# A change to a kernel

A Trainium2 kernel in raw Bass. Each change is traced through the code before it is run; then its result is given, and at the end why.

## The inputs

From the reference program:

~~~python
D_MODEL = 1024
BATCH = 1
SEQ = 512
DEPTH = 1
MEM_LEN = 256
CONV_W = 512
CONV_WIDTH = 3
ATT_HEADS = 8
ATT_DH = 64
ATT_W = ATT_HEADS * ATT_DH
MOBA_BLOCK = 256
MOBA_TOPK = 3
Q_CHUNK = 16
MEM_HEADS = 4
MEM_DH = 128
MEM_W = MEM_HEADS * MEM_DH
NUM_BUCKETS = 32
MAX_EXACT = NUM_BUCKETS // 2
MAX_DISTANCE = 1024
D_FF = 2816
FFN_CONV_WIDTH = 3
N_BRANCHES = 3
RMS_EPS = 1e-6
NEG = -1e30
IN_SPLITS = [CONV_W, CONV_W, CONV_W, ATT_W, ATT_W, ATT_W, MEM_W, D_MODEL, D_MODEL, D_MODEL]
IN_COLS = sum(IN_SPLITS)
IN_OFFSETS = list(np.cumsum(IN_SPLITS)[:-1])
HG_HEADS = 4
HG_DK = 128
HG_DV = 128
HG_WIDTH = HG_HEADS * HG_DV
SA_HEADS = 4
SA_DH = 64
SA_WIDTH = SA_HEADS * SA_DH
MEM_DH_2 = 64
MEM_WIDTH = MEM_HEADS * MEM_DH_2
MIX_WIDTH = HG_WIDTH + SA_WIDTH + MEM_WIDTH
IDX_HEADS = 8
IDX_DH = 64
TOPK_MAX = 256
N_MEM = 256
D_FF_2 = -(-8 * D_MODEL // (3 * 256)) * 256
CHUNK = 64
Q_BLOCK = 128
EPS = 1e-6
IN_WIDTH = sum(IN_SIZES)
f32 = jnp.float32
def setup_inputs(seed=0):
    out = dict(first_inputs(seed))
    for name, value in second_inputs(seed + 1).items():
        if name != "x":
            out[name + "_2"] = value
    return out
def setup_inputs(seed=0):
    import zlib
    import numpy as np
    out = dict(_drawn_inputs(seed))
    spreads = {}
    factors = {'g_mem': 7.573,
     'b_gate': 8.0,
     'ffn_conv_b': 5.857,
     'norm_mix_2': 6.531,
     'norm_mem_2': 41.967,
     'norm_ffn_2': 16.492,
     'hg_out_gain_2': 21.643,
     'sa_q_gain_2': 141.559,
     'sa_k_gain_2': 97.483,
     'mem_q_gain_2': 37.76,
     'mem_k_gain_2': 46.289}
    for name, (base, spread) in spreads.items():
        noise = np.random.default_rng([zlib.crc32(name.encode()), seed]).standard_normal(out[name].shape)
        drawn = base * np.exp(spread * noise) if base else spread * noise
        out[name] = __import__('jax').numpy.asarray(drawn.astype(out[name].dtype))
    for name, factor in factors.items():
        out[name] = (out[name] * factor).astype(out[name].dtype)
    return out
~~~

## The kernel

This version passes the check below. Parts that the changes do not touch are left out, as marked.

~~~python
import math
from contextlib import ExitStack
import numpy as np
import concourse.bass as bass
from concourse import mybir
F32 = mybir.dt.float32
F32R = mybir.dt.float32r
U8 = mybir.dt.uint8
ACT = mybir.ActivationFunctionType
ALU = mybir.AluOpType
AX = mybir.AxisListType
P = 128
D = 1024
KT = D // P
S = 512
TT = S // P
M = 256
MT = M // P
SLOT = 2048
COLS = SLOT // KT
DFF = 2816
FT = DFF // P
HEADS, DH = 8, 64
MHEADS, MDH = 4, 128
NB, NB_EXACT, NB_DIST = 32, 16, 1024
HG, HDK = 4, 128
SAH = 4
IDXH = 8
# ... lines 29 to 33 left out
VEC = {}
# ... lines 35 to 47 left out
FIRST = {}
_at = 0
for _name, _n in LOADS:
    FIRST[_name] = _at
# ... lines 52 to 66 left out
LEVEL_LOADS = ("sq", "sk", "mq", "sv")
# ... lines 68 to 82 left out
IW_SCALE = IDXH ** -0.5 * 64 ** -0.5
# ... lines 84 to 94 left out
class Slot:
    def __init__(self, bank, before, ready, load, per=0, ready_per=0):
        self.bank, self.before, self.ready, self.load = bank, before, ready, load
        self.per, self.ready_per = per, ready_per
def plan_banks():
    used, told = [0] * 8, [0] * 8
    slot = {}
    def use(key, bank, load=None):
        if load is None:
            told[bank] += 1
        slot[key] = Slot(bank, used[bank], told[bank] if load is None else load + 1, load)
        used[bank] += 1
    def tiles(name, n, banks=(0, 1, 2, 3), first=None, per=1):
        for t in range(n):
            last = first is not None and t % per == per - 1
            use((name, t), banks[t % len(banks)], first + t // per if last else None)
    def together(name, first):
        for t in range(4):
            use((name, t), (4, 5, 2, 3)[t], {1: first, 3: first + 1}.get(t))
    def loop(name, banks, times, ends, loads):
        own = [b for c, b in enumerate(banks) if c not in ends]
        for c, b in enumerate(banks):
            if c in ends:
                slot[name, c] = Slot(b, used[b] + banks[:c].count(b), ends[c] + 1, ends[c], banks.count(b), loads)
            else:
                earlier = [x for e, x in enumerate(banks[:c]) if e not in ends].count(b)
                slot[name, c] = Slot(b, used[b] + banks[:c].count(b), told[b] + earlier + 1, None, banks.count(b),
# ... lines 122 to 126 left out
    def norm(k):
        use(("sum", k), 7)
        use(("spread", k), 7)
    def attention(kind, n):
        for s in range(n):
            w = UNIT0[kind] + s
            if kind == "mem_2":
                use(("S", w), S_BANKS_2[(s // 2 if s < SAH * TT else s + 1) % 3])
            else:
                use(("S", w), S_BANKS[s % 4] if kind == "mem" else S_BANKS[s % 3])
            use(("T", w), T_BANK)
            use(("O", w), O_BANK_2 if kind == "att" and s // 2 % 2 else O_BANK)
    tiles("mem_k", 4, first=0, per=2)
    tiles("mem_v", 4, (4, 5, 2, 3), first=2, per=2)
    use(("spread", "mem"), 6)
    tiles("qm", 4, first=FIRST["qm"], per=2)
    use(("spread", "x"), 6)
    tiles("bias", 2, (4, 5))
    attention("mem", MHEADS * TT)
    tiles("v", 8, (2, 3), first=FIRST["v"], per=4)
    tiles("turn_mem", 4)
    tiles("q", 4, first=FIRST["q"], per=2)
    tiles("k", 4, first=FIRST["k"], per=2)
    attention("att", HEADS * TT)
    tiles("cc", 4, (2, 3), first=FIRST["cc"], per=2)
    tiles("cv", 4, (2, 3), first=FIRST["cv"], per=2)
    tiles("cb", 4, (2, 3), first=FIRST["cb"], per=2)
    tiles("turn_att", 4)
    loop("branch", [0, 1, 2, 3, 4, 5, 6, 7] * 2, 3,
         {c: FIRST["branch"] + m for m, c in enumerate((1, 3, 7, 9, 11, 15))}, 6)
    tiles("w_out", KT, first=FIRST["w_out"], per=2)
    norm("mix")
    use(("mem_k2", 0), 6, FIRST["mem_k2"])
    together("up_first", FIRST["up"])
    norm("ffn")
    tiles("up_second", 4, first=FIRST["up"] + 2, per=2)
    loop("up", [0, 1, 2, 3], FT // 2 - 2, {1: FIRST["up"] + 4, 3: FIRST["up"] + 5}, 2)
    loop("down", [0, 1, 2, 3], 2, {1: FIRST["down"] + 2, 3: FIRST["down"] + 5}, 6)
    norm("down")
# ... lines 166 to 172 stand in the diff
    for w in range(len(IDX)):
        use(("idx", w), 4 + w % 4)
    tiles("hf", 4, first=FIRST["hf"], per=2)
    tiles("hq", 4, first=FIRST["hq"], per=2)
    for t in range(16):
        use((LEVEL_LOADS[t // 4], t % 4), t % 3, FIRST["sq"] + t // 4 if t % 4 == 3 else None)
    for name in TURNS.values():
        tiles(name, 2, (3,))
    tiles("self", HG, (4, 5, 6, 7))
    for lv in range(LEVELS):
        tiles(("level", lv), 2, (4 + 2 * (lv % 2), 5 + 2 * (lv % 2)))
    attention("mem_2", 2 * SAH * TT)
    tiles("hi", 8, (2, 3), first=FIRST["hi"], per=4)
    tiles("hg", 8, (2, 3), first=FIRST["hg"], per=4)
    tiles("turn_kd", TT - 1, (TAIL_BANK,))
    tiles("state", TT - 1, (TAIL_BANK,))
    tiles("o_hg", TT, (TAIL_BANK,))
    tiles("turn_mix", KT)
    tiles("w_out_2", KT, (4, 5, 0, 1), first=FIRST["w_out_2"], per=2)
# ... lines 192 to 195 left out
    return slot
class Chain:
    def __init__(self, engine, sem):
        self.engine, self.sem, self.n, self.add = engine, sem, 0, 0
# ... lines 200 to 209 left out
def build(nc, A, out):
    slot = plan_banks()
    ctx = ExitStack()
    with ctx:
# ... lines 214 to 218 left out
        h_hi = at("h_hi", 16 * K, [KT, S], F32R)
        h_lo = at("h_lo", 32 * K, [KT, S], F32R)
# ... lines 221 to 230 left out
        ident = at("ident", small + 2816, [P])
        ones = at("ones", small + 3328, [P])
        st = at("st", small + 3840, [6, 16])
# ... lines 234 to 236 left out
        rms = at("rms", AR + 96 * K, [S])
# ... lines 238 to 277 left out
        g_tok = [at("g_tok0", AR + 64 * K, [TT, COLS]), at("g_tok1", AR + 26 * K, [TT, COLS])]
# ... lines 279 to 285 left out
        iw = at("iw", AR + 31 * K + 512, [TT, IDXH])
# ... lines 287 to 289 left out
        ik = [at(f"ik{s}", AR + (40 + 2 * s) * K, [S]) for s in range(2)]
        relu = [at(f"relu{s}", AR + (44 + 2 * s) * K, [S]) for s in range(2)]
        iwT = at("iwT", AR + 16 * K, [S])
# ... lines 293 to 307 left out
        th = [at(f"th{s}", AR + (24 + s) * K, [COLS]) for s in range(2)]
# ... lines 309 to 315 left out
        bank = [ctx.enter_context(nc.psum_tensor(f"bank{b}", [P, 512], F32)) for b in range(8)]
        def sem(name):
            return ctx.enter_context(nc.semaphore(name))
# ... lines 319 to 323 left out
        bank_free = [sem(f"bank_free{b}") for b in range(8)]
# ... lines 325 to 348 left out
        act_gate = sem("act_gate")
        prod = sem("prod")
        a_up = sem("a_up")
        a_down = sem("a_down")
        relu_used = sem("relu_used")
        heads_sq = sem("heads_sq")
        heads_ms = sem("heads_ms")
        heads_norm = sem("heads_norm")
        log_in, log_ready, log_used = sem("log_in"), sem("log_ready"), sem("log_used")
        hq_ready = sem("hq_ready")
        rms_col = sem("rms_col")
        up_ready, low_ready, z_ready, prefix_ready = sem("up_ready"), sem("low_ready"), sem("z_ready"), sem("prefix_ready")
        suffix_ready, kk_ready = sem("suffix_ready"), sem("kk_ready")
# ... lines 362 to 367 stand in the diff
        def vcol(name, j):
            return vec[:, VEC[name] + j:VEC[name] + j + 1]
        def turn(key, i=None):
            return slot[key].before if i is None else slot[key].before + slot[key].per * i
        def completion(key, i=None):
            s_ = slot[key]
            value = s_.ready if i is None else s_.ready + s_.ready_per * i
            return (bank_ready[s_.bank] if s_.load is None else w_used), value
        def scores(w):
            unit, _, _, keys = UNITS[w]
            return slice(w % 2 * M, (w % 2 + 1) * M) if unit == "mem_2" else slice(0, keys)
        def values(w, width):
            return slice(w % 2 * width, (w % 2 + 1) * width) if w >= UNIT0["att"] else slice(0, width)
        def B(key):
            return bank[slot[key].bank]
        @block.sync
        def _(sp):
# ... lines 385 to 408 left out
            def lead_piece(c):
                piece = slice(PIECES[c], PIECES[c + 1])
                sp.dma_start(lead[:, piece, :, :], A["lead"][:, piece, :, :]).then_inc(lead_in[c], 16)
            def x_half(c):
                half = slice(c * KT // 2, (c + 1) * KT // 2)
# ... lines 414 to 420 left out
            sp.dma_start(ident[:, :], A["ident"]).then_inc(const_in, 16)
# ... lines 422 to 431 left out
            sp.wait_ge(bank_free[slot["bias", 1].bank], turn(("bias", 1)) + 1)
# ... lines 433 to 446 left out
            stream(FIRST["down"] + 2, FIRST["idx"] + 1)
# ... lines 448 to 450 left out
            stream(FIRST["idx"] + 1, NLOADS)
            for j in range(KT):
                sp.wait_ge(bank_free[j % 4], turn(("down_2", j % 4), j // 4) + 1)
# ... lines 454 to 456 left out
        def _(pool):
# ... lines 458 to 461 left out
            pool.wait_ge(bank_free[O_BANK], turn(("O", UNIT0["att"] - 1)) + 1)
# ... lines 463 to 471 left out
            pool.wait_ge(bank_free[slot["spread", "x_2"].bank], turn(("spread", "x_2")) + 1)
# ... lines 473 to 478 left out
            pool.wait_ge(*completion(("turn_km", 1)))
# ... lines 480 to 485 left out
        def _(act):
            link = Chain(act, act_step)
            n = {"sq": 0, "heads": 0, "x": 0}
            def ready(key, i=None):
                act.wait_ge(*completion(key, i))
            def frees(key, ins):
                ins.then_inc(bank_free[slot[key].bank], 1)
            def round_w(m, i=None, per=0):
# ... lines 494 to 502 left out
                nc.scalar.activation(w_hi[PLACE[m]][:, :], raw[m % 2][:, :], ACT.Copy).then_inc(hi_ready, 1)
# ... lines 504 to 508 left out
            def root(width, sem_in, value):
                act.wait_ge(sem_in, value)
                nc.scalar.activation(st[:, 1, 0:width], st[:, 0, 0:width], ACT.Sqrt).then_inc(root_ready, 1)
            def norm_root(name, tokens):
                root(tokens // P, bank_free[7], turn(("sum", name)) + 1)
            def raised(hi, src, gain, j):
                nc.scalar.activation(hi, src, ACT.Copy, scale=vcol(gain, j)).then_inc(rounded, 1)
# ... lines 516 to 519 left out
            def tokens_out(name, dst, first=0, count=TT):
                for t in range(first, first + count):
                    ready((name, t))
                    frees((name, t), nc.scalar.activation(dst(t), B((name, t))[:, 0:COLS], ACT.Copy,
                                                          scale=st[:, 5, t % TT:t % TT + 1]))
            def turned(name, tiles, dst, scale=1.0):
                for j in tiles:
                    ready((name, j))
                    nc.scalar.activation(dst(j), B((name, j))[:, :], ACT.Copy, scale=scale).then_inc(rounded, 1)
            def attention(kind, count, between=None):
                rb, tb = (row, pT) if kind in ("mem", "att") else (row_2, pT_2)
                for s in range(count + LAG):
# ... lines 532 to 540 left out
                    if s < count:
# ... lines 542 to 552 left out
                        scale = MDH ** -0.5 if kind == "mem" else 1.0
                        if kind == "mem_2":
                            scale = q_root[:, int(unit == "mem_2"), 0, SAH * i + h:SAH * i + h + 1]
# ... lines 556 to 564 left out
            def wait_own(key):
                act.wait_ge(bank_free[slot[key].bank], turn(key) + 1)
# ... lines 567 to 569 left out
            for c in range(3):
                act.wait_ge(lead_in[c], 16)
                piece = slice(PIECES[c], PIECES[c + 1])
                nc.scalar.activation(w_hi[0][:, :].rearrange("p (k c) -> p k c", k=KT)[:, piece, :], lead[:, piece, 1, :],
                                     ACT.Copy).then_inc(hi_ready if c == 2 else hi_piece, 1)
# ... lines 575 to 597 left out
            act.wait_ge(rms_col, 1)
            for m in range(2):
                for t in (2 * m, 2 * m + 1):
                    ready(("mem_v", t))
                    frees(("mem_v", t), nc.scalar.activation(mv[:, t % 2, m * COLS:(m + 1) * COLS],
                                                             B(("mem_v", t))[:, 0:COLS], ACT.Copy,
                                                             scale=st[:, 5, 8 + t % 2:9 + t % 2]))
# ... lines 605 to 628 left out
            for t in range(4):
                wait_own(("cb", t))
                nc.scalar.activation(br_hi[:, t, :], cy[:, t, :], ACT.Copy).then_inc(rounded, 1)
            def merged_hi(j):
                act.wait_ge(merge_add, 4 + 16 + j + 1)
                nc.scalar.activation(br_hi[:, j, :], merged[:, j, :], ACT.Copy).then_inc(rounded, 1)
            def gates(i, last=False):
                for half in range(2):
                    for m in range(3):
                        round_w(FIRST["branch"] + 3 * half + m + 1, i, 6)
                        for t in range(2 * m, 2 * m + 2) if m < 2 else ():
                            c = 8 * half + t
                            act.wait_ge(bank_free[slot["branch", c].bank], turn(("branch", c), i) + 1)
# ... lines 642 to 652 left out
            for m in range(4):
# ... lines 654 to 656 left out
                for j in (2 * m, 2 * m + 1):
# ... lines 658 to 661 left out
                    frees(("w_out", j), nc.scalar.activation(mixed[:, j, :], B(("w_out", j))[:, :], ACT.Copy))
# ... lines 663 to 666 left out
            def next_input(gain, j):
                n["x"] += 1
                act.wait_ge(x_ready, n["x"])
                raised(h_hi[:, j, :], x[:, j, :], gain, j)
# ... lines 671 to 678 left out
            keep_rms("ffn", rms)
            def up_turn(name, it, i=None):
                for m in range(2):
# ... lines 682 to 685 left out
                    for c in (2 * m, 2 * m + 1):
                        key = (name, c)
                        act.wait_ge(bank_free[slot[key].bank], turn(key, i) + 1)
# ... lines 689 to 691 left out
                        nc.scalar.activation(y[c][:, :], tap[c % 2][:, :], ACT.Identity,
                                             bias=vec[:, bass.ds(j + VEC["ffn_conv_b"], 1)],
                                             scale=vec[:, bass.ds(j + (VEC["ffn_conv_w"] + 2 * 2 * FT), 1)]
# ... lines 695 to 699 left out
                for c in range(2):
                    act.wait_ge(prod, 2 * it + (c + 1))
                    nc.scalar.activation(a_hi[:, bass.ds(1024 * it + 512 * c, 512)], y[2 + c][:, :], ACT.Copy
# ... lines 703 to 708 left out
            for g in range(4):
# ... lines 710 to 718 left out
                for j in (2 * g, 2 * g + 1):
                    ready(("down", j % 4), j // 4)
                    squares(B(("down", j % 4))[:, :])
                    frees(("down", j % 4), nc.scalar.activation(down[:, j * S:(j + 1) * S], B(("down", j % 4))[:, :],
                                                                ACT.Copy))
            norm_root("down", S + M)
            round_w(FIRST["idx"])
            act.wait_ge(rms_col, 3)
            def memory_out(key, t, bank_cols, dst, last):
                ready(key)
                ins = nc.scalar.activation(dst[:, t, :], B(key)[:, bank_cols], ACT.Copy,
                                           scale=st[:, 5, 10 + t:11 + t])
                if last:
                    frees(key, ins)
            for t in range(MT):
                memory_out(("mem_k2", 0), t, slice(t * M, (t + 1) * M), km_tok, t == MT - 1)
            for j in range(2):
                next_input("norm_mix_2", j)
            for t in range(MT):
                memory_out(("mem_v2", t), t, slice(0, M), vm, True)
            for j in range(2, KT):
                next_input("norm_mix_2", j)
            wait_own(("mem_k2", 0))
            head_squares(km_tok[:, :, :], km_sq[:, :, :])
            head_root(MT * SAH)
# ... lines 744 to 757 stand in the diff
                    ready(("turn_km", f))
                    ins = nc.scalar.activation(kmT[odd][rows_, f, :], B(("turn_km", f))[rows_, 0:M], ACT.Copy,
# ... lines 760 to 765 stand in the diff
                    act.wait_ge(relu_used, w - 1)
                keys = P * (i + 1)
                frees(("idx", w), nc.scalar.activation(relu[w % 2][:, 0:keys], B(("idx", w))[:, 0:keys], ACT.Relu))
            def turned_heads(name, dst, gain):
                for f in range(2):
                    ready((name, f))
                    if name == "turn_sk":
                        nc.scalar.activation(dst[0][0:64, f, :], B((name, f))[0:64, :], ACT.Copy,
                                             scale=vcol(gain, 0)[0:64, :])
                        frees((name, f), nc.scalar.activation(dst[1][64:P, f, :], B((name, f))[64:P, :], ACT.Copy,
                                                              scale=vcol(gain, 0)[64:P, :]))
                        continue
                    frees((name, f), nc.scalar.activation(dst[:, f, :], B((name, f))[:, :], ACT.Copy,
                                                              scale=vcol(gain, 0)))
            round_w(FIRST["hf"] + 1)
            for m in range(2):
                round_w(FIRST["hf"] + m + 2)
                for t in (2 * m, 2 * m + 1):
                    wait_own(("hf", t))
# ... lines 785 to 787 left out
            link(nc.scalar.activation(abs_z[:, :], abs_z[:, :], ACT.Exp, scale=-1.0))
# ... lines 789 to 797 left out
            nc.scalar.activation(kk[:, :], sfx[:, :], ACT.Exp, scale=-1.0).then_inc(kk_ready, 1)
            for lv in range(LEVELS):
# ... lines 800 to 808 left out
                nc.scalar.activation(pairs(z[lv % 2])[:, :, 0, :], pairs(sfx)[:, :, 0, :], ACT.Exp, scale=-1.0
# ... lines 810 to 821 left out
                if lv == LEVELS - 1:
                    act.wait_ge(suffix_ready, LEVELS)
                    ready(("self", HG - 1))
                    nc.scalar.activation(kk[:, :], sfx[:, :], ACT.Exp, scale=-1.0).then_inc(decayed, 1)
# ... lines 826 to 831 left out
            def value_gate_tail(s):
                if s % 2 == 0 and 2 <= s <= 16:
                    if s == 2:
                        ready((("level", LEVELS - 1), 1))
                    tokens_out("hi", lambda t: v_hg[:, t % 4, t // 4 * COLS:(t // 4 + 1) * COLS], first=s // 2 - 1,
                               count=1)
                if s % 2 == 0 and 18 <= s <= 32:
# ... lines 839 to 842 left out
                    half_ = st[:, 5, 12 + t % TT:13 + t % TT]
                    nc.scalar.activation(g_tok[t // TT][:, t % TT, :],
                                         B(("hg", t))[:, 0:COLS], ACT.Copy, scale=half_)
                    if t >= 2:
                        act.wait_ge(gate_done, t - 1)
                    ins = nc.scalar.activation(th[t % 2][:, :], B(("hg", t))[:, 0:COLS], ACT.Tanh, scale=half_)
                    frees(("hg", t), ins)
# ... lines 850 to 854 left out
                if TAIL <= s < TAIL + 3:
                    c = s - TAIL
                    ready(("turn_kd", c))
                    frees(("turn_kd", c), nc.scalar.activation(kT[:, c, :, :], B(("turn_kd", c))[:, :]
                                                               .rearrange("p (h d) -> p h d", d=HDK), ACT.Copy))
                if TAIL + 6 <= s < TAIL + 10:
# ... lines 861 to 866 left out
                    frees(("o_hg", c), nc.scalar.activation(mix[:, c, MIX_HG:MIX_SA], B(("o_hg", c))[:, :], ACT.Copy))
# ... lines 868 to 884 left out
            def up_2_turn(name, i=None):
# ... lines 886 to 888 left out
                for c in range(2):
                    act.wait_ge(bank_free[slot[name, c].bank], turn((name, c), i) + 1)
# ... lines 891 to 905 left out
        def _(dve):
            link = Chain(dve, dve_step)
            n = {"sum": 0, "root": 0, "low": 0, "heads": 0}
            def ready(key, i=None):
                dve.wait_ge(*completion(key, i))
            def frees(key, ins):
                ins.then_inc(bank_free[slot[key].bank], 1)
            def wait_free(key, i=None):
                dve.wait_ge(bank_free[slot[key].bank], turn(key, i) + 1)
# ... lines 915 to 951 left out
            def norm_scale(name, tokens, keep=None, extra=0):
# ... lines 953 to 958 left out
                if extra:
                    nc.vector.tensor_copy(st[:, 5, 10:12], st[:, 2, tokens // P:width]).then_inc(rms_col, 1)
                if keep is not None:
# ... lines 962 to 965 left out
                    ins.then_inc(rms_col, 1)
                make_diag(tokens // P)
            def low_part(lo, src, hi, key=None):
# ... lines 969 to 971 left out
                if key is not None:
                    dve.wait_ge(split, n["low"])
                    dve.sem_inc(bank_free[slot[key].bank], 1)
# ... lines 975 to 1016 left out
            def attention(kind, count, bias_of, dst, between=None):
                rb = row if kind in ("mem", "att") else row_2
                for s in range(count + LAG + 1):
# ... lines 1020 to 1030 left out
                    elif s < count:
# ... lines 1032 to 1035 left out
                        scale = -1.0
                        if kind == "mem_2":
                            scale = q_root[:, 0, 1, SAH * i + h:SAH * i + h + 1]
                        if UNITS[w][0] == "mem":
                            link(nc.vector.reduce_max(mx[:, w % 8, 0:1], S_, AX.X))
                            scale = -MDH ** -0.5
# ... lines 1042 to 1050 left out
                    if s >= LAG + 1 and kind != "mem":
                        w = UNIT0[kind] + s - LAG - 1
                        if w % 2:
# ... lines 1054 to 1058 left out
                            nc.vector.tensor_tensor(
# ... lines 1060 to 1062 left out
                                ).then_inc(bank_free[slot["O", w].bank], 2)
# ... lines 1064 to 1077 left out
            def token_norm(tokens, first, keep):
# ... lines 1079 to 1084 left out
                nc.vector.tensor_copy(st[:, 5, keep:keep + count], st[:, 2, 0:count]).then_inc(rms_col, 1)
# ... lines 1086 to 1103 left out
            for j in range(KT):
# ... lines 1105 to 1107 left out
                if j in (4, 6):
                    for t in (2, 3) if j == 4 else (0, 1):
                        dve.wait_ge(bank_free[6], turn(("spread", "mem")) + 1)
# ... lines 1111 to 1175 left out
            def merges(i, last=False):
                for half in range(2):
# ... lines 1178 to 1186 left out
                    for t in range(4):
# ... lines 1188 to 1192 left out
                        dve.sem_inc(bank_free[4 + t], 1)
# ... lines 1194 to 1276 left out
            dve.wait_ge(bank_free[3], turn(("down", 3), 1) + 1)
# ... lines 1278 to 1281 left out
            split_w(FIRST["idx"])
            def head_norm(src, sq, tokens, keep=None):
# ... lines 1284 to 1286 left out
                heads = lambda a: a[:, :, :].rearrange("p t (h d) -> p (t h) d", d=64)
                link(nc.vector.tensor_reduce(st[:, 0, 0:width], heads(sq), AX.X, ALU.add))
                link(nc.vector.tensor_scalar(st[:, 0, 0:width], st[:, 0, 0:width], 1.0 / 64, EPS, ALU.mult, ALU.add))
                dve.sem_inc(heads_ms, 1)
                inverse_root(width)
                if keep is not None:
                    link(nc.vector.tensor_copy(q_root[:, keep, 0, :], st[:, 2, :]))
                    link(nc.vector.tensor_scalar(q_root[:, keep, 1, :], st[:, 2, :], -1.0, None, ALU.mult))
                    return
                nc.vector.tensor_tensor(heads(src), heads(src), st[:, 2, 0:width].unsqueeze(2)
                                        .to_broadcast([P, width, 64]), ALU.mult).then_inc(heads_norm, 1)
            head_norm(km_tok, km_sq, M)
            norm_scale("x_2", S, keep=0)
            split_w(FIRST["hf"])
# ... lines 1301 to 1312 stand in the diff
            dve.wait_ge(mask_in, 32)
            wait_free(("iw", 0))
            for w, (i, h) in enumerate(IDX):
                keys = P * (i + 1)
                wait_free(("idx", w))
                if w:
                    dve.wait_ge(relu_used, w)
                nc.vector.scalar_tensor_tensor(out=sel[:, i, 0:keys], in0=relu[w % 2][:, 0:keys],
                                               scalar=iw[:, i, h:h + 1], in1=sel[:, i, 0:keys], op0=ALU.mult,
                                               op1=ALU.add).then_inc(relu_used, 1)
            dve.wait_ge(relu_used, len(IDX))
            for i in range(1, TT):
                link(nc.vector.tensor_tensor(sel[:, i, P * i:P * (i + 1)], sel[:, i, P * i:P * (i + 1)], causal[:, :],
                                             ALU.add))
            def top_keys(first, last):
                for r in range(first, last):
                    i, step = 1 + r // (TOPK // 8), r % (TOPK // 8)
                    scores = sel[:, i, 0:P * (i + 1)]
                    link(nc.vector.max(st[:, 4, 0:8], scores))
                    link(nc.vector.match_replace(scores, in_to_replace=st[:, 4, 0:8], in_values=scores,
# ... lines 1333 to 1335 left out
            for m in range(2):
                if m == 0:
                    split_w(FIRST["hf"] + 1)
                for t in (2 * m, 2 * m + 1):
                    ready(("hf", t))
                    normal("hf", t, lf[:, t * S:(t + 1) * S])
                split_w(FIRST["hf"] + m + 2)
# ... lines 1343 to 1358 left out
            nc.vector.tensor_scalar(st[:, 5, 12:16], st[:, 5, 0:4], 0.5, None, ALU.mult).then_inc(half_rms, 1)
            def keep(h, lv, key):
                ready(key)
                frees(key, nc.vector.copy_predicated(
# ... lines 1363 to 1365 left out
            def keep_level(lv):
                l_, rows = 1 << lv, slice(0, LEVEL_ROWS[lv])
                for c in range(2):
# ... lines 1369 to 1375 left out
                    if lv == LEVELS - 1:
                        frees(key, nc.vector.tensor_copy(upper, made))
                        continue
                    frees(key, nc.vector.copy_predicated(
# ... lines 1380 to 1409 left out
            def value_gate_tail(s):
# ... lines 1411 to 1422 left out
                if TAIL + 3 <= s < TAIL + 6:
# ... lines 1424 to 1434 left out
                    dve.sem_inc(bank_free[slot["state", c].bank], 1)
# ... lines 1436 to 1471 left out
            for j in range(2, KT):
                if j < 6:
                    low_gained(mo_lo[:, j, :], B(("turn_mix", j))[:, :], "hg_out_gain", mo_hi[:, j, :], 0)
                    dve.wait_ge(split, n["low"])
                    dve.sem_inc(bank_free[slot["turn_mix", j].bank], 1)
# ... lines 1477 to 1527 left out
        def _(pe):
            n = {"diag": 0, "heads": 0}
            def claim(key, i=None):
                if slot[key].before or i is not None:
                    pe.wait_ge(bank_free[slot[key].bank], turn(key, i))
            def done(key, ins):
                ins.then_inc(completion(key)[0], 1)
            def weights(m, i=None, per=0):
                pe.wait_ge(lo_ready, m + 1 if i is None else m + 1 + per * i)
            def product(o, lh, ll, rh, rl, first, last):
                nc.tensor.matmul(o, lh, rh, start=first, stop=False)
                nc.tensor.matmul(o, lh, rl, start=False, stop=False)
                return nc.tensor.matmul(o, ll, rh, start=False, stop=last)
            def w(m, hi, ktiles=KT):
                return (w_hi if hi else w_lo)[PLACE[m]][:, :].rearrange("p (k c) -> p k c", k=ktiles)
            def feature_tile(o, m, c, ah, al, tokens=S, ktiles=KT, fresh=None, first=True, last=True, kk_=None,
                             inside=None):
                for kt in range(kk_ or ktiles):
                    if fresh is not None:
                        pe.wait_ge(split, fresh + kt + 1)
                    cs = slice(c * P, (c + 1) * P)
                    ins = product(o[:, 0:tokens], w(m, 1, ktiles)[:, kt, cs], w(m, 0, ktiles)[:, kt, cs], ah(kt),
                                  al(kt), first and kt == 0, last and kt == (kk_ or ktiles) - 1)
                    if inside is not None:
                        inside(kt)
                return ins
# ... lines 1554 to 1563 left out
            H = (lambda kt: h_hi[:, kt, :], lambda kt: h_lo[:, kt, :])
# ... lines 1565 to 1587 left out
            def together(name, first, fresh, norm_name, lag):
                for step in range(KT + lag):
                    for load in range(2):
# ... lines 1591 to 1598 left out
                        for c in range(2):
                            cs = slice(c * P, (c + 1) * P)
# ... lines 1601 to 1608 left out
            def spread_inside(name, at_kt):
                def inside(kt):
# ... lines 1611 to 1613 left out
            def sum_inside(at_kt, *args):
                def inside(kt):
# ... lines 1616 to 1629 left out
            def attention(kind, count, qk, vv, between=None):
                rb, tb = (row, pT) if kind in ("mem", "att") else (row_2, pT_2)
                for s in range(count + LAG + 1):
                    if LAG <= s < count + LAG and UNITS[UNIT0[kind] + s - LAG][0] in ("mem", "mem_2"):
                        u_ = UNIT0[kind] + s - LAG
                        pe.wait_ge(exp_ready, u_ + 1)
                        pe.sem_inc(bank_free[slot["S", u_].bank], 1)
# ... lines 1637 to 1663 left out
                    if s >= LAG + 1:
# ... lines 1665 to 1668 left out
                        pe.wait_ge(bank_free[slot["T", u_].bank], turn(("T", u_)) + 1)
# ... lines 1670 to 1682 left out
            def wait_all(name, keys):
                for key in keys:
                    pe.wait_ge(bank_free[slot[name, key].bank], turn((name, key)) + 1)
            for c in range(2):
                claim(("mem_k", c))
            for kt in range(KT):
# ... lines 1689 to 1693 left out
                for c in range(2):
                    cs = slice(c * P, (c + 1) * P)
# ... lines 1696 to 1729 left out
            def value_steps(s):
                for p_ in range(4 * s, 4 * s + 4) if s < MHEADS * TT else ():
                    t, kt = divmod(p_, KT)
                    ld, key, ts = FIRST["v"] + t // TT, ("v", t), slice(t % TT * P, (t % TT + 1) * P)
# ... lines 1734 to 1742 left out
            def all_read(kind, count):
                for w_ in range(UNIT0[kind] + count - 4, UNIT0[kind] + count):
                    pe.wait_ge(bank_free[slot["O", w_].bank], turn(("O", w_)) + 1)
# ... lines 1746 to 1754 left out
            def conv_steps(s):
                for p_ in range(KT * s // 3, KT * (s + 1) // 3):
                    tile, kt = divmod(p_, KT)
                    ld, key = FIRST["cc"] + tile // 2, (("cc", "cv", "cb")[tile // 4], tile % 4)
                    cs = slice(tile % 2 * P, (tile % 2 + 1) * P)
                    if kt == 0:
                        weights(ld)
                        claim(key)
                    ins = product(B(key)[:, :], w(ld, 1)[:, kt, cs], w(ld, 0)[:, kt, cs], h_hi[:, kt, :],
                                  h_lo[:, kt, :], kt == 0, kt == KT - 1)
# ... lines 1765 to 1771 left out
            def branches(i):
                for half in range(2):
                    for m in range(3):
                        ld = FIRST["branch"] + 3 * half + m
                        weights(ld, i, 6)
                        if m == 2:
                            pe.wait_ge(split, LOW_END["conv"])
                        for c in range(2 if m < 2 else 4):
                            key = ("branch", 8 * half + 2 * m + c)
                            claim(key, i)
                            if m < 2:
                                ins = feature_tile(B(key), ld, c, *H)
                            else:
                                ins = feature_tile(
                                    B(key), ld, c, lambda kt: branch(br_hi, i, kt), lambda kt: branch(br_lo, i, kt),
# ... lines 1787 to 1791 left out
            for m in range(4):
                weights(FIRST["w_out"] + m)
                for c in range(2):
                    key = ("w_out", 2 * m + c)
                    claim(key)
                    done(key, feature_tile(B(key), FIRST["w_out"] + m, c, lambda kt: br_hi[:, kt, :],
# ... lines 1798 to 1802 left out
            for t in range(MT):
                ins = token_tile(B(("mem_k2", 0))[:, t * M:(t + 1) * M], FIRST["mem_k2"], t, mn2_hi, mn2_lo,
                                 inside=spread_inside("mix", 4) if t else sum_inside(4, "mix", S))
            done(("mem_k2", 0), ins)
            together("up_first", FIRST["up"], LOW_END["mem_k2"], "ffn", 0)
            for m in range(2):
                weights(FIRST["up"] + 2 + m)
                for c in range(2):
                    key = ("up_second", 2 * m + c)
                    claim(key)
                    done(key, feature_tile(B(key), FIRST["up"] + 2 + m, c, *H,
                                           inside=spread_inside("ffn", 5) if m + c == 0 else None))
            def up(name, static):
                with pe.Fori(0, FT // 2 - static) as i:
                    for m in range(2):
                        ld = FIRST[name] + 2 * static + m
                        weights(ld, i, 2)
                        for c in range(2):
                            claim((name, 2 * m + c), i)
                            done((name, 2 * m + c), feature_tile(B((name, 2 * m + c)), ld, c, *H))
            def down_(name, hidden):
                with pe.Fori(0, 2) as i:
                    for g in range(2):
                        for c in range(2):
                            claim((name, 2 * g + c), i)
                        for m in range(3):
                            ld = FIRST[name] + 3 * g + m
                            weights(ld, i, 6)
                            pe.wait_ge(a_down, hidden + min(8 * m + 8, FT))
                            for c in range(2):
                                ins = feature_tile(
                                    B((name, 2 * g + c)), ld, c,
# ... lines 1835 to 1841 left out
            up("up", 2)
            down_("down", 2)
            pe.wait_ge(split, LOW_END["mem_2"])
            weights(FIRST["mem_v2"])
            for t in range(MT):
                key = ("mem_v2", t)
                claim(key)
                done(key, token_tile(B(key)[:, 0:COLS], FIRST["mem_v2"], t, mn2_hi, mn2_lo,
                                     inside=spread_inside("down", 4) if t else
                                     sum_inside(4, "down", S, (ssq, S), (ssq_mem, M))))
            together("iq", FIRST["iq"], LOW_END["mem_2"], "x_2", 0)
            def turn_heads(name, src, tokens):
                n["heads"] += 1
                pe.wait_ge(heads_norm, n["heads"])
# ... lines 1856 to 1884 stand in the diff
                                                   ik[h % 2][:, 0:P * (i + 1)], start=True, stop=True))
            for t in range(1, 4):
                ld = FIRST["hf"] + t // 2
                weights(ld)
                claim(("hf", t))
                done(("hf", t), feature_tile(B(("hf", t)), ld, t % 2, *H))
            feature_loads("hq", 2)
            def load_tokens(name, ld):
                weights(ld)
                for t in range(TT):
                    claim((name, t))
                    done((name, t), token_tile(B((name, t))[:, 0:COLS], ld, t, h_hi, h_lo))
            def chunk(a, h, c):
                return a[:, h * S + c * P:h * S + (c + 1) * P]
            def level_products(first, last):
                for p_ in range(first, last):
                    t, kt = divmod(p_, KT)
                    ld, key, ts = FIRST["sq"] + t // 4, (LEVEL_LOADS[t // 4], t % 4), slice(t % TT * P, (t % TT + 1) * P)
                    if p_ in TURNS or p_ - 3 in TURNS:
# ... lines 1904 to 1912 left out
                        for i in range(TT):
                            ins = nc.tensor.transpose(B((name, f))[:, i * P:(i + 1) * P], src[:, i, f * P:(f + 1) * P],
                                                      ident[:, :])
                        done((name, f), ins)
                    if kt == 0:
                        if t % 4 == 0:
                            weights(ld)
                        claim(key)
                    ins = product(B(key)[:, 0:COLS], h_hi[:, kt, ts], h_lo[:, kt, ts], w(ld, 1)[:, kt, :],
                                  w(ld, 0)[:, kt, :], kt == 0, kt == KT - 1)
# ... lines 1923 to 1951 left out
            def tail(k):
                if 0 <= k < 3:
# ... lines 1954 to 1957 left out
                    for h in range(HG):
                        ins = nc.tensor.transpose(B(("turn_kd", c))[:, h * P:(h + 1) * P], chunk(kk, h, c), ident[:, :])
                    done(("turn_kd", c), ins)
                elif 3 <= k < 6:
                    c = k - 3
                    claim(("state", c))
                    pe.wait_ge(bank_free[slot["turn_kd", c].bank], turn(("turn_kd", c)) + 1)
# ... lines 1965 to 1980 left out
            def mix_turn(j):
                claim(("turn_mix", j))
                for t in range(TT):
                    ins = nc.tensor.transpose(B(("turn_mix", j))[:, t * P:(t + 1) * P], mix[:, t, j * P:(j + 1) * P],
                                              ident[:, :])
                done(("turn_mix", j), ins)
            def value_gate_tail(s):
                for p_ in range(4 * s, 4 * s + 4) if s < 2 * SAH * TT else ():
                    t, kt = divmod(p_, KT)
                    ld, key, ts = FIRST["hi"] + t // TT, (("hi", "hg")[t // 8], t % 8), slice(t % TT * P, (t % TT + 1) * P)
                    if kt == 0:
                        weights(ld)
                        claim(key)
                    ins = product(B(key)[:, 0:COLS], h_hi[:, kt, ts], h_lo[:, kt, ts], w(ld, 1)[:, kt, :],
                                  w(ld, 0)[:, kt, :], kt == 0, kt == KT - 1)
# ... lines 1996 to 1998 left out
                if s in (2 * SAH * TT, 2 * SAH * TT + 1):
                    pe.wait_ge(bank_free[O_BANK], turn(("O", UNIT0["sa"] - 1)) + 1)
# ... lines 2001 to 2009 left out
            def out_product(c, kt):
                ld, key, cs = FIRST["w_out_2"], ("w_out_2", c), slice(c * P, (c + 1) * P)
                if kt == 0:
                    weights(ld)
                    claim(key)
                pe.wait_ge(split, LOW_END["x_2"] + kt + 1)
                ins = product(B(key)[:, :], w(ld, 1)[:, kt, cs], w(ld, 0)[:, kt, cs], mo_hi[:, kt, :], mo_lo[:, kt, :],
# ... lines 2017 to 2030 left out
            for m in range(1, 4):
                weights(FIRST["w_out_2"] + m)
                for c in range(2):
                    key = ("w_out_2", 2 * m + c)
                    claim(key)
                    done(key, feature_tile(B(key), FIRST["w_out_2"] + m, c, lambda kt: mo_hi[:, kt, :],
# ... lines 2037 to 2043 left out
def bucket_onehot():
    dist = np.arange(1024) - (S - 1)
    n = np.maximum(dist, NB_EXACT).astype(np.float32)
    large = NB_EXACT + (np.log(n / np.float32(NB_EXACT)) / np.float32(math.log(NB_DIST / NB_EXACT))
                        * np.float32(NB - NB_EXACT)).astype(np.int32)
    bucket = np.where(dist < NB_EXACT, dist, np.minimum(large, NB - 1))
    bucket = np.where(dist < 0, NB, bucket)
    return (bucket[None, :] == np.arange(NB + 1)[:, None]).astype(np.float32)
def level_masks():
    s, t = np.arange(P)[:, None], np.arange(P)[None, :]
    out = np.zeros((P, LEVELS + 1, P), np.uint8)
# ... lines 2055 to 2058 left out
def packed(w, cols=COLS, ktiles=KT):
    return w.reshape(ktiles, P, -1, cols).transpose(2, 1, 0, 3).reshape(-1, P, ktiles * cols)
def mixed_rows(w):
    hg, sa, mem = w[:HG * HDK], w[HG * HDK:HG * HDK + SAH * 64], w[HG * HDK + SAH * 64:]
    return np.concatenate([mem, hg, sa], 0)
def lay_out_weights(a):
    w_in, w_in2 = a["w_in"][0], a["w_in_2"][0]
    o = np.cumsum([0, 512, 512, 512, 512, 512, 512, 512, 1024, 1024, 1024])
    cb, cc, cv, q, k, v, qm, ga, gb, gc = (packed(w_in[:, o[j]:o[j + 1]]) for j in range(10))
    branches = []
    for g, w in ((ga, a["w_conv_out"]), (gb, a["w_attn_out"]), (gc, a["w_mem_out"])):
        w = packed(w[0], 512, 4)
        branches += [g[0:2], w[0:1], g[2:4], w[1:2]]
    def up(w):
        a_, g_ = packed(w[:, :DFF]), packed(w[:, DFF:])
        return np.stack([a_, g_], 1).reshape(2 * DFF // COLS, P, SLOT)
    def down(w):
        w = np.pad(w, ((0, 3 * 8 * P - DFF), (0, 0))).reshape(3, 8, P, 4, COLS)
# ... lines 2077 to 2083 stand in the diff
             packed(hq), packed(sq), packed(sk), packed(mq), packed(sv), packed(hi), packed(hg),
             packed(mixed_rows(a["w_out_2"][0])), up(a["w_ffn_in_2"][0]), down(a["w_ffn_out_2"][0])]
    return np.ascontiguousarray(np.concatenate(parts, 0))
def columns(a):
    col = lambda x: x.reshape(-1, P).T
    names = ["g_pre_mix", "g_post_mix", "g_pre_ffn", "g_post_ffn", "g_mem", "norm_mix_2", "norm_mem_2",
             "norm_ffn_2", "b_gate", "conv_mix_w", "ffn_conv_w", "ffn_conv_b"]
    heads = [np.tile(a[x + "_2"].reshape(-1), 2)[:, None] for x in ("sa_q_gain", "mem_q_gain", "sa_k_gain",
                                                                    "mem_k_gain")]
    heads.append(col(a["hg_out_gain_2"]))
    return np.ascontiguousarray(np.concatenate([col(a[x]) for x in names] + heads, 1))
def partition_rows(a):
    return np.ascontiguousarray(a.T.reshape(KT, P, -1).transpose(1, 0, 2))
def kernel(**inputs):
    import concourse.bacc as bacc
    from concourse.bass_utils import run_bass_kernel_spmd
    a = {name: np.asarray(value) for name, value in inputs.items()}
    weights = lay_out_weights(a)
    arrays = {
        "weights": weights,
        "xT": partition_rows(a["x"][0]),
        "lead": np.stack([partition_rows(a["mem"][0]), weights[0].reshape(P, KT, COLS)], 2),
# ... lines 2106 to 2110 left out
        "ident": np.eye(P, dtype=np.float32),
        "onehot": bucket_onehot(),
        "masks": level_masks(),
        "causal": np.where(np.arange(P)[None, :] <= np.arange(P)[:, None], 0, NEG).astype(np.float32),
# ... lines 2115 to 2122 left out
    return np.ascontiguousarray(r.results[0]["outT"].T)[None]
~~~

## The check

Each version is built for the chip and then run in the instruction-level simulator with its race detector on. The run must end, and the outputs must be finite and agree with the reference within bounds. A version can fail by a data race, a semaphore race, a deadlock, NaN or inf, wrong values, a read of memory that it has not written, or a refusal by the build. The simulator fills memory that was never written with NaN and refuses most reads of bytes that still belong to an earlier tile. The race detector takes semaphore waits and drains, with what follows from them, as order. Queue order serves between TensorE's matmuls and transposes, except in the row-tile case below; on another engine it does not order a compute instruction's write after an earlier compute instruction's read, whatever the distance. It also counts as data races, when nothing orders them, two engines on one PSUM bank and 32-partition quadrant, reads included; two matmuls from different row tiles of one tiling mode into one bank and quadrant; and two Pool instructions in which different Q7 cores both read or both write the same 16 partitions, the cores being counted from each operand's start partition. A wait on an engine's compute instruction covers its earlier compute instructions. Most reads of SBUF or PSUM bytes last written under another tensor's name are refused, padding included.

## Change 1, to the kernel above

~~~diff
--- before.py
+++ after.py
@@ -166,7 +166,6 @@
     tiles("mem_v2", 2, first=FIRST["mem_v2"], per=2)
     together("iq", FIRST["iq"])
     norm("x_2")
-    use(("iwT", 0), 1)
     use(("ik", 0), 3, FIRST["idx"])
     use(("iw", 0), 2)
     tiles("turn_km", 2, (4, 5))
@@ -362,6 +361,7 @@
         decayed, state_ready = sem("decayed"), sem("state_ready")
         stored = sem("stored")
         padded = sem("padded")
+        iw_rows, ik_odd_in = sem("iw_rows"), sem("ik_odd_in")
         half_rms = sem("half_rms")
         gate_half, gate_done, hg_scaled = sem("gate_half"), sem("gate_done"), sem("hg_scaled")
         block = ctx.enter_context(nc.Block())
@@ -744,14 +744,10 @@
             norm_root("x_2", S)
             round_w(FIRST["hf"])
             keep_rms("x_2", rms)
-            ready(("iwT", 0))
-            frees(("iwT", 0), nc.scalar.activation(iwT[0:IDXH, :], B(("iwT", 0))[0:IDXH, :], ACT.Copy))
-            ready(("iw", 0))
-            act.wait_ge(rms_col, 4)
-            for t in range(TT):
-                ins = nc.scalar.activation(iw[:, t, :], B(("iw", 0))[:, t * IDXH:(t + 1) * IDXH], ACT.Copy,
-                                           scale=st[:, 5, 4 + t:5 + t])
-            frees(("iw", 0), ins)
+            ready(("ik", 0))
+            nc.scalar.activation(iwT[64:64 + IDXH, :], B(("ik", 0))[64:64 + IDXH, :], ACT.Copy).then_inc(iw_rows, 1)
+            wait_own(("ik", 0))
+            nc.scalar.dma_start(ik[1][64:P, :], ik[0][0:64, :]).then_inc(ik_odd_in, 16)
             for odd in range(2):
                 rows_ = slice(64 * odd, 64 * odd + 64)
                 for f in range(2):
@@ -760,6 +756,12 @@
                                                scale=vcol("mem_k_gain", 0)[rows_, :])
                     if odd:
                         frees(("turn_km", f), ins)
+            ready(("iw", 0))
+            act.wait_ge(rms_col, 4)
+            for t in range(TT):
+                ins = nc.scalar.activation(iw[:, t, :], B(("iw", 0))[:, t * IDXH:(t + 1) * IDXH], ACT.Copy,
+                                           scale=st[:, 5, 4 + t:5 + t])
+            frees(("iw", 0), ins)
             for w, (i, h) in enumerate(IDX):
                 ready(("idx", w))
                 if w >= 2:
@@ -1301,12 +1303,11 @@
             link(nc.vector.memset(ik[0][64:P, :], 0.0))
             link(nc.vector.memset(ik[1][0:64, :], 0.0))
             wait_free(("spread", "x_2"))
+            ready(("ik", 0))
+            frees(("ik", 0), nc.vector.tensor_tensor(ik[0][0:64, :], B(("ik", 0))[0:64, :], rms[0:64, :], ALU.mult))
             for t in (3, 0, 1, 2):
                 ready(("iq", t))
                 normal("iq", t, iq[:, t, :])
-            ready(("ik", 0))
-            link(nc.vector.tensor_tensor(ik[0][0:64, :], B(("ik", 0))[0:64, :], rms[0:64, :], ALU.mult))
-            frees(("ik", 0), nc.vector.tensor_tensor(ik[1][64:P, :], B(("ik", 0))[64:P, :], rms[64:P, :], ALU.mult))
             link(nc.vector.tensor_scalar(vec[:, VEC["sa_q_gain"]:VEC["sa_q_gain"] + 2],
                                          vec[:, VEC["sa_q_gain"]:VEC["sa_q_gain"] + 2], 64 ** -0.5, None, ALU.mult))
             dve.wait_ge(set_up, 3)
@@ -1856,29 +1857,30 @@
                 turns(name, 2, lambda f, t: src[:, t, f * P:(f + 1) * P], tokens // P)
             ld = FIRST["idx"]
             weights(ld)
-            claim(("iwT", 0))
+            claim(("ik", 0))
             for kt in range(KT):
-                ins = product(B(("iwT", 0))[0:IDXH, :], w(ld, 1)[:, kt, P:P + IDXH], w(ld, 0)[:, kt, P:P + IDXH],
-                              h_hi[:, kt, :], h_lo[:, kt, :], kt == 0, kt == KT - 1)
+                cs = slice(0, 64 + IDXH)
+                ins = product(B(("ik", 0))[0:64 + IDXH, :], w(ld, 1)[:, kt, cs], w(ld, 0)[:, kt, cs], h_hi[:, kt, :],
+                              h_lo[:, kt, :], kt == 0, kt == KT - 1)
                 if kt == 4:
                     norm_spread("x_2")
-            done(("iwT", 0), ins)
+            done(("ik", 0), ins)
             def turn_iw(kt):
-                if kt == 6:
+                if kt == 3:
                     claim(("iw", 0))
-                    pe.wait_ge(bank_free[slot["iwT", 0].bank], turn(("iwT", 0)) + 1)
+                    pe.wait_ge(iw_rows, 1)
                     for t in range(TT):
                         ins = nc.tensor.transpose(B(("iw", 0))[:, t * IDXH:(t + 1) * IDXH],
-                                                  iwT[0:IDXH, t * P:(t + 1) * P], ident[0:IDXH, 0:IDXH])
+                                                  iwT[64:64 + IDXH, t * P:(t + 1) * P],
+                                                  ident[64:64 + IDXH, 64:64 + IDXH])
                     done(("iw", 0), ins)
-            claim(("ik", 0))
-            done(("ik", 0), feature_tile(B(("ik", 0)), ld, 0, *H, inside=turn_iw))
             turn_heads("turn_km", km_tok, M)
             weights(FIRST["hf"])
             claim(("hf", 0))
-            done(("hf", 0), feature_tile(B(("hf", 0)), FIRST["hf"], 0, *H))
+            done(("hf", 0), feature_tile(B(("hf", 0)), FIRST["hf"], 0, *H, inside=turn_iw))
             wait_all("iq", range(4))
             wait_all("ik", range(1))
+            pe.wait_ge(ik_odd_in, 16)
             for w_, (i, h) in enumerate(IDX):
                 claim(("idx", w_))
                 done(("idx", w_), nc.tensor.matmul(B(("idx", w_))[:, 0:P * (i + 1)], iq[:, h // 2, i * P:(i + 1) * P],
@@ -2077,7 +2079,7 @@
         return w.transpose(3, 0, 2, 1, 4).reshape(12, P, SLOT)
     o = np.cumsum([0, 512, 512, 512, 512, 256, 256, 256, 512, 64, 8, 256])
     hq, hf, hi, hg, sq, sk, sv, iq, ik, iw, mq = (w_in2[:, o[j]:o[j + 1]] for j in range(11))
-    idx = packed(np.pad(np.concatenate([ik, ik, iw], 1), ((0, 0), (0, COLS - 136))))
+    idx = packed(np.pad(np.concatenate([ik, iw], 1), ((0, 0), (0, COLS - 72))))
     kv2 = packed(a["w_mem_kv_2"][0])
     parts = [packed(a["w_mem_kv"][0]), qm, v, q, k, cc, cv, cb, *branches, packed(a["w_out"][0]), kv2[0:1],
              up(a["w_up"][0]), down(a["w_down"][0]), kv2[1:2], packed(iq), idx, packed(hf),
~~~

### Trace

1. Hunks in order.
 - Plan: `use(("iwT", 0), 1)` goes; `("ik", 0)` stays in bank 3, `("iw", 0)` in bank 2.
 - Semaphores: `iw_rows` and `ik_odd_in` are new.
 - ACT, first: copies rows 64:72 of the `ik` bank to `iwT[64:72]`, waits for the `ik` bank to be freed, then issues a DMA `ik[0][0:64]` to `ik[1][64:P]`.
 - ACT, second: the `iw` copies move behind the `turn_km` copies.
 - DVE: the `ik` multiply moves in front of the three-way `iq` loop, and only `ik[0]` is written.
 - PE: one product of 72 output rows into bank 3 replaces the `iwT` and `ik` products; the transposes move into `hf` 0 at kt 3; a wait on `ik_odd_in` is added before the `idx` matmuls.
 - Host: `idx` columns become ik 0:64, iw 64:72, padding 184.

2. Host layout. 64 + 8 + 184 = 256 = COLS, so `COLS - 72` is the right pad. `cs = slice(0, 64 + IDXH)` is columns 0:72, giving ik on rows 0:64 and iw on rows 64:72. Layout and product agree.

3. Plan with one tile fewer in bank 1. Both `used[1]` and `told[1]` drop by one for every later key. The PE `done`, the ACT `frees` and the claim of `iwT` all went too. All the printed later waits come from `turn` and `completion`, so bank 1 stays consistent.

4. Now the bank 3 sequence. `together("iq", FIRST["iq"])` places t = 0..3 in `(4, 5, 2, 3)[t]`, so `("iq", 3)` is in bank 3. `norm("x_2")` uses bank 7 twice. Then `use(("ik", 0), 3, FIRST["idx"])` follows. Let `("iq", 3)` have `before` = b. Then `("ik", 0)` has `before` = b + 1. The claim is `pe.wait_ge(bank_free[slot[key].bank], turn(key, i))`, so PE needs `bank_free[3] >= b + 1`, which means `("iq", 3)` has been freed. b + 1 is not zero, so the claim is really issued.

5. Who frees `("iq", 3)`? The only reader of it in the printed streams is DVE, `normal("iq", t, iq[:, t, :])` in `for t in (3, 0, 1, 2)`. The body of `normal` is left out, but PE's `wait_all("iq", range(4))` waits for `turn + 1` on those banks, and the ACT lines from `norm_root("x_2", S)` through the `turn_km` copies, all printed in the diff, have no read or free of an `iq` tile. So the increment comes with DVE's `normal`.

6. What stands before that `normal` on DVE in the new code? In order: `wait_free(("spread", "x_2"))`, then `ready(("ik", 0))`, then the `ik` multiply, then the loop starting at t = 3. `ready(("ik", 0))` is a wait on `w_used >= FIRST["idx"] + 1`, and that increment is attached by `done(("ik", 0), ins)` to the last matmul of the new product. Question: can that matmul run before `("iq", 3)` is freed?

7. PE by hand. `weights(ld)` passes once the low part of the `idx` load is ready. Next is `claim(("ik", 0))`, needing `bank_free[3] >= b + 1`. The count is b at this moment plus whatever frees `("iq", 3)`, and nothing else between the two slots uses bank 3. PE stops here, before kt = 0. The middle trip kt = 4, with `norm_spread("x_2")`, and the last trip kt = 7, with `done`, are never reached.

8. The other side. DVE stops at `wait_free(("spread", "x_2"))`: bank 7 is freed for the spread by ACT's `keep_rms("x_2", rms)`, which needs the spread matmul, and that is issued by PE at kt == 4 of the blocked product. So DVE is held even before `ready(("ik", 0))`. Two cycles close:
 - PE claim of `ik` needs `normal` of iq 3, which needs the spread, which is issued behind the claim.
 - PE claim of `ik` needs `normal` of iq 3, which stands behind `ready(("ik", 0))`, which needs `done` behind the claim.

9. Could the old code have had the same shape, making this reading wrong? There, the product carrying `norm_spread("x_2")` claimed `("iwT", 0)` in bank 1, which no `iq` tile uses. The spread ran there, DVE then did iq 3 first, bank 3 came free, and `claim(("ik", 0))` came only afterwards. The DVE order had `ready(("ik", 0))` after the loop. So the old shape had neither cycle, and the removed bank 1 tile was what broke them.

10. Could the spread arrive some other way? `together("iq", FIRST["iq"], LOW_END["mem_2"], "x_2", 0)` has left-out lines and receives the norm's name. If it issued the spread too, a second one at kt == 4 would be out of step with the single `use(("spread", k), 7)`. Even if it did, the second cycle of step 8, through `ready(("ik", 0))`, stays.

11. Remaining places, briefly. Early freeing of bank 3 by DVE while ACT still reads rows 64:72: PE waits `iw_rows >= 1` in `hf` 0, before it can claim `("hf", 3)` in bank 3, so that is covered. DVE reads quadrants 0 and 1, ACT quadrant 2, and the Trainium skill's PSUM page lets different quadrants of one bank be accessed together. The transposes start at partition 64 with `ident[64:72, 64:72]`, a legal row tile and a true 8 by 8 identity; `iwT[64:72]` is written by ACT under that name first.

12. The DMA: ACT waits for the DVE increment before issuing it, PE waits for the full 16 of `ik_odd_in` before `idx`, and the destination half is disjoint from the memset half `ik[1][0:64]`. Whether `kmT` shares bytes with `iwT` at AR + 16K, now that the `turn_km` copies precede `ready(("iw", 0))`, rests on left-out lines and stays open; execution never gets that far.

13. Weighing. The circular wait of steps 7 and 8 does not depend on timing: PE waits on bank 3, DVE on PE, ACT on PE's spread. It comes before any of the new accesses. The possible overlap of step 12 is later and only possible. The forecast is a deadlock at `claim(("ik", 0))`.

Verdict before the run: it deadlocks (chance of passing: 3 in 100).

### Result

The version deadlocked.

~~~text
DeadlockException: Deadlock detected!
simulate(): machine quiescent with 40 timeline(s) still parked — deadlock:
  core 0 I-10718: parked on SemWait { wait: SyncWait { sync_type: semaphore, id: 103, ant_name: Some("lo_ready"), wait_mode: sem_ge_reg, wait_value: None, wait_reg: Some("SP_tmp_367") }, receive_overhead_ns: 0 }
  core 0 I-1428: parked on SemWait { wait: SyncWait { sync_type: semaphore, id: 112, ant_name: Some("bank_ready7"), wait_mode: sem_ge_imm, wait_value: Some(40), wait_reg: None }, receive_overhead_ns: 8 }
  core 0 I-3632: parked on SemWait { wait: SyncWait { sync_type: semaphore, id: 120, ant_name: Some("bank_free7"), wait_mode: sem_ge_imm, wait_value: Some(46), wait_reg: None }, receive_overhead_ns: 11 }
  core 0 I-423: parked on SemWait { wait: SyncWait { sync_type: semaphore, id: 120, ant_name: Some("bank_free7"), wait_mode: sem_ge_imm, wait_value: Some(46), wait_reg: None }, receive_overhead_ns: 35 }
  core 0 I-8125: parked on SemWait { wait: SyncWait { sync_type: semaphore, id: 116, ant_name: Some("bank_free3"), wait_mode: sem_ge_imm, wait_value: Some(39), wait_reg: None }, receive_overhead_ns: 29 }
[cut]
~~~

## Trying a fix

Steps 7 and 8 found this. `bank_free3` >= 39 is PE's `claim(("ik", 0))`, awaiting the free of iq 3. `bank_free7` >= 46 awaits the `x_2` spread behind that claim, and `bank_ready7` >= 40 is likely ACT's wait for it. Bank 1 serves, as for `iwT` before.

~~~diff
--- before.py
+++ after.py
@@ -167,5 +167,5 @@
     together("iq", FIRST["iq"])
     norm("x_2")
-    use(("ik", 0), 3, FIRST["idx"])
+    use(("ik", 0), 1, FIRST["idx"])
     use(("iw", 0), 2)
     tiles("turn_km", 2, (4, 5))
~~~

Bank 1 holds no iq tile, so the claim needs only the free of `("mem_v2", 1)`, which came before the old `iwT` product too. The spread and `done` then precede the DVE loop, closing both cycles. `hf` 1 claims bank 1 only after PE has waited for `iw_rows` in `hf` 0. The remaining risk is left-out addresses: `kmT` copies or Pool writes after `turn_km` might touch `iwT` before its transposes. Chance of passing: 77 in 100.

The patched version passed the check.

The run confirms that both circular waits are gone; it was not run on a chip. The patch cures the fault: the claim no longer needs an iq tile, the change keeps its parts, and no wait is added. The pass shows no clobbered `iwT` in the simulator, but the `kmT` and Pool addresses stay unprinted. That `bank_ready7` is likely ACT's wait is a guess at left-out lines.

## Why change 1 failed

A claim on a PSUM bank must not depend on work that its own queue issues behind it. The rule is in the code's own semaphore waits, and the Trainium skill's page on debugging hangs lists unsatisfiable waits as a cause. Before the change the spread rode on the `iwT` product in bank 1, and DVE did iq 3 before `ready(("ik", 0))`. A chip would hang too (not run).

The trace in hindsight. The forecast was right; steps 7 and 8 decided it. Three statements are false. Step 1 has "the three-way `iq` loop"; `(3, 0, 1, 2)` has four trips. Step 9 ends by saying that the removed bank 1 tile was what broke both cycles. It broke only the first. The second was absent because DVE had `ready(("ik", 0))` after the loop; with the bank 1 tile kept and the DVE order changed, `claim(("ik", 0))` in bank 3 would still wait in a circle. Step 5 says that the ACT lines through the `turn_km` copies are all printed in the diff; `ready(("turn_km", f))` and the line after it stand only in the kernel's listing, and they touch no `iq` tile. The forecast rests on none of the three.

Step 8's claim that `keep_rms` frees the spread bank rests on left-out lines. Step 5 infers the free inside `normal`, also unprinted. On step 10's doubt, the parked wait on `bank_ready7` suggests that the spread was not issued earlier; the message does not prove it. Step 12's doubt on `kmT` and `iwT` was left open by the failing run. The patched version keeps those copies in the same order and passed, with no race and no wrong values in the simulator.

To carry over. When a product that carries another step's work (here a norm spread) moves to a different PSUM bank, check that the bank's previous tile can be freed without that work and without the product's own completion, and follow the reader's queue up to the freeing instruction.
